# A change to a kernel

A Trainium2 kernel in raw Bass. Each change is traced through the code before it is run; then its result is given, and at the end why.

## The inputs

From the reference program:

~~~python
D_MODEL = 1024
BATCH = 1
SEQ = 128
DEPTH = 2
DEC_BATCH = 1
DEC_SEQ = 512
PAST_LEN = 128
GRID_W = 64
HEAD_DIM = 64
MLA_HEADS = 6
MLA_Q_LORA = 256
MLA_KV_LORA = 128
MLA_NOPE = 64
MLA_ROPE = 32
MLA_V = 64
NA_HEADS = 4
NA_WIN_ROWS = 8
NA_WIN_COLS = 16
GQA_HEADS = 6
GQA_KV_HEADS = 2
MIX_W = MLA_HEADS * MLA_V + NA_HEADS * HEAD_DIM + GQA_HEADS * HEAD_DIM
D_FF = -(-8 * D_MODEL // (3 * 256)) * 256
ROPE_THETA = 10000.0
Q_BLOCK = 128
EPS = 1e-6
NEG_INF = -1e30
OFF_CKV = MLA_Q_LORA
OFF_KROPE = OFF_CKV + MLA_KV_LORA
OFF_NA = OFF_KROPE + MLA_ROPE
OFF_GQA = OFF_NA + 3 * NA_HEADS * HEAD_DIM
OFF_GK = OFF_GQA + GQA_HEADS * HEAD_DIM
OFF_GV = OFF_GK + GQA_KV_HEADS * HEAD_DIM
IN_COLS = OFF_GV + GQA_KV_HEADS * HEAD_DIM
kernel_name = 'hybrid_mla_natten_gqa_diffusion_step'
~~~

The reference program's inputs, by name, type and shape:

~~~text
x_prompt: float32 [1, 128, 1024]
x_sample: float32 [1, 512, 1024]
cache_mla_ckv: float32 [1, 2, 128, 128]
cache_mla_krope: float32 [1, 2, 128, 32]
cache_na_k: float32 [1, 2, 128, 4, 64]
cache_na_v: float32 [1, 2, 128, 4, 64]
cache_gqa_k: float32 [1, 2, 128, 2, 64]
cache_gqa_v: float32 [1, 2, 128, 2, 64]
c: float32 [1, 1024]
c_ctx: float32 [1024]
w_ada: float32 [2, 1024, 6144]
b_ada: float32 [2, 6144]
norm_mix_g: float32 [2, 1024]
norm_ffn_g: float32 [2, 1024]
w_in: float32 [2, 1024, 1824]
mla_q_norm_g: float32 [2, 256]
mla_kv_norm_g: float32 [2, 128]
w_q_up: float32 [2, 256, 576]
w_kv_up: float32 [2, 128, 768]
na_rpb: float32 [2, 4, 15, 31]
gqa_q_norm_g: float32 [2, 64]
gqa_k_norm_g: float32 [2, 64]
w_out: float32 [2, 1024, 1024]
w_gate: float32 [2, 1024, 2816]
w_up: float32 [2, 1024, 2816]
w_down: float32 [2, 2816, 1024]
final_norm_g: float32 [1024]
~~~

## The kernel

This version passes the check below. Parts that the changes do not touch are left out, as marked.

~~~python
from contextlib import ExitStack
import concourse.bass as bass
from concourse import mybir
F32 = mybir.dt.float32
F32R = mybir.dt.float32r
ALU = mybir.AluOpType
ACT = mybir.ActivationFunctionType
AX = mybir.AxisListType
P = 128
DM = 1024
KD = DM // P
LAT, CTX, T = 512, 128, 640
HALF = T // 2
NT = T // P
DEPTH = 2
EPS = 1e-6
GRID_W, ROWS = 64, 8
OFF_CKV, OFF_KR, OFF_NA = 256, 384, 416
# ... lines 19 to 21 left out
G_V = OFF_G + 512
IN_COLS = G_V + 128
IC = 8
ICW = IN_COLS // IC
QW = 576
FF = 2816
# ... lines 28 to 35 stand in the diff
HD_SCALE = 0.125
HEADS = [("na", h) for h in range(4)] + [("mla", h) for h in range(6)] + [("gqa", h) for h in range(6)]
PAIR_TILE = [3, 4, 0, 1, 2, 5, 6, 7]
NH = len(HEADS)
NP = NH // 2
UNITS = 5 * NH
# ... lines 42 to 101 left out
MISC_AT = {s: n for n, s in enumerate(MISC)}
# ... lines 103 to 109 stand in the diff
def v_at(pair):
    return pair if pair < 2 else pair - 3
def last_t_of(g):
    return T_AT[("T", g, 4)]
def build(nc, a, out):
    ctx = ExitStack()
    with ctx:
        def sem(name):
            return ctx.enter_context(nc.semaphore(name))
# ... lines 119 to 130 stand in the diff
        qn_g = sb("qn_g", [P, DEPTH, 2])
# ... lines 132 to 137 left out
        stat = sb("stat", [P, NT, 10])
# ... lines 139 to 146 left out
        rinv = sb("rinv", [P, UNITS])
# ... lines 148 to 153 left out
        s1.close()
        hT = sb("hT", [P, KD, 2, T], F32R)
        s2 = ExitStack()
# ... lines 157 to 163 stand in the diff
        sl = sb("sl", [P, 2, HALF], F32, s3)
        mm = sb("mm", [P, 2, HALF], F32, s3)
        wo_raw = sb("wo_raw", [P, 2, KD, P], F32, s3)
        wo = sb("wo", [P, 2, 2, KD, P], F32R, s3)
        dw_raw = sb("dw_raw", [P, 2, DM], F32, s3)
        s3.close()
        z = sb("z", [P, NT, IN_COLS])
        qm = sb("qm", [P, NT, QW])
        sb("z_end", [P, 32])
# ... lines 173 to 178 stand in the diff
        s4.close()
        s5 = ExitStack()
        gw_raw = sb("gw_raw", [P, 2, KD, 256], F32, s5)
        gw = sb("gw", [P, 2, 2, KD, 256], F32R, s5)
        dw = sb("dw", [P, 2, 2, DM], F32R, s5)
        s5.close()
        V = sb("V", [P, 2, 2, 6, 192], F32R)
        K = sb("K", [P, 2, 2, KEYS], F32R)
        Q = sb("Q", [P, 2, 2, T], F32R)
# ... lines 188 to 193 stand in the diff
        const_in = sem("const_in")
# ... lines 195 to 204 stand in the diff
        ss_done = sem("ss_done")
# ... lines 206 to 212 left out
        wi_in = [sem(f"wi_in{i}") for i in range(2)]
        wi_hi = sem("wi_hi")
# ... lines 215 to 221 stand in the diff
        cstat = sem("cstat")
        cstat_ms = sem("cstat_ms")
# ... lines 224 to 248 left out
        max_ready = sem("max_ready")
        exp_done = sem("exp_done")
        rinv_ready = sem("rinv_ready")
        p_ready = sem("p_ready")
        pT_ps = sem("pT_ps")
        pT_hi = sem("pT_hi")
        pT_ready = sem("pT_ready")
        pv_done = sem("pv_done")
# ... lines 257 to 271 left out
        mm_ready = sem("mm_ready")
# ... lines 273 to 278 stand in the diff
        passed_pe = sem("passed_pe")
        passed_sc = sem("passed_sc")
        passed_po = sem("passed_po")
        y_out = sem("y_out")
        XD = KD + FB * KD
        def settled(eng, passed):
            eng.sem_inc(passed, 1)
# ... lines 286 to 289 left out
        def v_sources(g, q):
            kind, h = HEADS[g]
            pair = g // 2
            res = []
            for slot in range(2):
                c0 = NA_V + 64 * (h + slot) if kind == "na" else G_V + 64 * ((h + slot) // 3)
                cc = 64 * (h + slot) if kind == "na" else 64 * ((h + slot) // 3)
                cache = vc_na if kind == "na" else vc_g
                d0 = 128 * slot
# ... lines 299 to 314 stand in the diff
            for w in in_flight(u, 2):
                ve.wait_ge(exp_done, l * UNITS + w + 1)
                ve.reciprocal(rinv[:, w:w + 1], rsum[:, w:w + 1]).then_inc(rinv_ready, 1)
        def norm_unit(po, l, u):
            g, i = u // 5, u % 5
            kind = HEADS[g][0]
            if i == 4:
                t = probs_p[:, g % 2, :]
            elif kind == "na":
                t = probs[:, g % 2, i, 0:(NA_M[i][1] - NA_M[i][0] + 2) * P]
            else:
                t = probs[:, g % 2, i, :]
            po.wait_ge(rinv_ready, l * UNITS + u + 1)
            settled(po, passed_po)
# ... lines 329 to 352 stand in the diff
                    sp.dma_start(kc_na[64 * r:64 * r + 64], a["na_kT"][l]).then_inc(small_in, 16)
                    sp.dma_start(kc_g[64 * r:64 * r + 64], a["g_kT"][l]).then_inc(small_in, 16)
                sp.dma_start(kc_mla[:], a["ckvT"][l]).then_inc(small_in, 16)
# ... lines 356 to 370 stand in the diff
                    sp.dma_start(out[name][l], z[:, tile, c0:c0 + w]).then_inc(kv_out, 16)
# ... lines 372 to 379 stand in the diff
                sp.wait_ge(misc_done, l * NM + NM)
# ... lines 381 to 406 left out
        def _(pe):
            def split_mm(dst, lh, ll, rh, rl, start, stop):
# ... lines 409 to 421 stand in the diff
                    m = pe.matmul(ps[:, j, 0:HALF], ones[:], sq[:, k % 2, j * HALF:(j + 1) * HALF],
                                  start=k == 0, stop=k == KD - 1, skip_group_check=True)
                m.then_inc(ss_done, 1)
            prev7 = [None]
            def take7(l):
                done, per_layer, n = prev7[0]
                pe.wait_ge(done, l * per_layer + n)
            def misc_step(l, what, g):
# ... lines 430 to 466 left out
                else:
                    tiles = [0, 1, 2, 3] if what == "Va" else [4, 5]
                    for n, t in enumerate(tiles):
                        k0 = {4: 640, 5: LAT}.get(t, t * P)
                        src = [wkv[:, q, h * P:(h + 2) * P].rearrange("p (a b) -> p a b", a=2)[:, :, 64:P] for q in range(2)]
                        m = split_mm(ps[:, 7, n * P:(n + 1) * P], ckvT[:, 0, k0:k0 + P], ckvT[:, 1, k0:k0 + P],
# ... lines 473 to 489 stand in the diff
                        n = c * NT + t
                        if c == 0 and t == 0:
                            for k in range(KD):
                                pe.wait_ge(h_ready, l * 2 * KD + k + 1)
                                m = split_mm(ps[:, 0, 0:ICW], hT[:, k, 0, 0:P], hT[:, k, 1, 0:P],
# ... lines 495 to 497 left out
                        if n >= 6:
                            pe.wait_ge(z_done, l * IC * NT + n - 5)
                        for k in range(KD):
                            m = split_mm(ps[:, n % 6, 0:ICW], hT[:, k, 0, t * P:(t + 1) * P], hT[:, k, 1, t * P:(t + 1) * P],
# ... lines 502 to 508 stand in the diff
# ... lines 509 to 532 left out
                for s in SCHED:
                    if s[0] == "S":
                        _, g, i = s
# ... lines 536 to 551 left out
                        for n, (bank, c0, w, k0) in enumerate(parts):
                            dst = ps[:, bank, c0:c0 + w]
# ... lines 554 to 557 left out
                            else:
                                pe.matmul(dst, Q[:, gb, 0, qs], K[:, gb, 0, k0:k0 + w], start=first, stop=False,
                                          skip_group_check=True)
# ... lines 561 to 568 stand in the diff
                        n = T_AT[s]
                        if mt == 0:
                            pe.wait_ge(p_ready, l * UNITS + 5 * g + 4)
                        if n >= 2:
                            pe.wait_ge(pT_ready, l * TS + n - 1)
                        a0, a1 = na_range(mt) if kind == "na" else (0, 3)
# ... lines 575 to 583 left out
                        def pv(g=g, mt=mt, n=n, a0=a0, a1=a1):
                            pair, slot = g // 2, g % 2
                            if slot == 0 and mt == 0:
                                if kind_of_pair(pair) == "mla":
                                    pe.wait_ge(misc_done, l * NM + MISC_AT[("Vb", 2 * pair)] + 1)
                                else:
                                    pe.wait_ge(v_ready, l * NV + v_at(pair) + 1)
                                if pair > 0:
                                    pe.wait_ge(o_ready, l * NP + pair)
# ... lines 593 to 596 left out
                            m = split_mm(ps[:, 6, cols], lh, ll, pT[:, n % 2, 0, cols], pT[:, n % 2, 1, cols],
                                         slot == 0 and mt == 0, False)
                            m.then_inc(pv_done, 1)
                        pending.append(pv)
                    elif s[0] == "TP":
                        pair = s[1]
                        n = T_AT[s]
                        pe.wait_ge(p_ready, l * UNITS + 10 * pair + 10)
                        pe.wait_ge(pT_ready, l * TS + n - 1)
                        for slot in range(2):
                            m = pe.transpose(ps[:, 4 + n % 2, slot * P:(slot + 1) * P], probs_p[:, slot, :], ident[:])
                        m.then_inc(pT_ps, 1)
                        flush()
                        def pvp(pair=pair, n=n):
# ... lines 611 to 625 left out
                for o in range(KD):
# ... lines 627 to 634 stand in the diff
                            m = split_mm(ps[:, 2 + 2 * (o % 3) + j, 0:HALF], wo[:, o % 2, 0, k, :], wo[:, o % 2, 1, k, :],
# ... lines 636 to 684 left out
        def _(sc):
# ... lines 686 to 712 left out
            def misc_hi_part(l, what, g):
# ... lines 714 to 735 left out
                else:
                    pair = g // 2
                    if what == "Va" and pair >= 2:
                        sc.wait_ge(pv_done, l * TS + T_AT[("TP", pair - 2)] + 1)
                    t0, n = (0, 4) if what == "Va" else (4, 2)
                    dst = v_slots(pair, 0, t0, n)
                    i = sc.activation(dst, ps[:, 7, 0:n * P].rearrange("p (t a b) -> p t a b", t=n, a=2), ACT.Copy)
                i.then_inc(misc_hi, 1)
            def exponentials(l, u):
# ... lines 745 to 747 left out
                sc.wait_ge(max_ready, l * UNITS + u + 1)
                if i == 0 and g >= 2:
                    sc.wait_ge(pT_ps, l * TS + last_t_of(g - 2) + 1)
                if i == 4:
                    if g >= 2:
                        sc.wait_ge(pT_ps, l * TS + T_AT[("TP", g // 2 - 1)] + 1)
                    src, dst = ps[:, bk, 0:P], probs_p[:, g % 2, :]
                elif kind == "na":
                    w = (NA_M[i][1] - NA_M[i][0] + 2) * P
                    src, dst = ps[:, bk, 0:w], probs[:, g % 2, i, 0:w]
                else:
# ... lines 759 to 772 stand in the diff
                    if c >= 2:
# ... lines 774 to 779 stand in the diff
                    for t in range(NT):
# ... lines 781 to 797 stand in the diff
                        sc.activation(stat[:, :, 0:2], stat[:, :, 0:2], ACT.Sqrt).then_inc(cstat_rms, 1)
                sc.wait_ge(z_done, l * IC * NT + IC * NT)
# ... lines 800 to 802 left out
                for e in range(4):
# ... lines 804 to 807 left out
                    if e < 2:
                        sc.activation(cqT[:, e, 0, 0:LAT], ps[:, e, :], ACT.Copy, scale=qn_g[:, l, e:e + 1]).then_inc(cT_hi, 1)
# ... lines 810 to 823 left out
                for s in SCHED:
# ... lines 825 to 827 left out
                    elif s[0] in ("T", "TP"):
# ... lines 829 to 837 left out
                        sc.activation(pT[:, n % 2, 0, c0:c1], ps[:, 4 + n % 2, c0:c1], ACT.Copy).then_inc(pT_hi, 1)
                    elif s[0] == "OUT":
                        pair = s[1]
                        o = PAIR_TILE[pair]
                        sc.wait_ge(pv_done, l * TS + T_AT[("TP", pair)] + 1)
                        sc.activation(hT[:, o, 0, 0:LAT], ps[:, 6, :], ACT.Copy)
                        sc.activation(hT[:, o, 0, LAT:T], ps[:, 7, 0:P], ACT.Copy).then_inc(o_hi, 1)
                    elif s[0] == "C":
                        cached_keys(l, s[1])
# ... lines 847 to 852 stand in the diff
# ... lines 853 to 855 left out
                        sc.activation(ztmp[:], z[:, t, OFF_G:G_V], ACT.Square).then_inc(gsq, 1)
                    elif s[0] == "GR":
                        sc.wait_ge(cstat_ms, 2 * l + 2)
                        sc.activation(stat[:, :, 2:10], stat[:, :, 2:10], ACT.Sqrt).then_inc(cstat_rms, 1)
                    elif s[0] == "V":
                        g = s[1]
                        pair = g // 2
                        if pair >= 2:
                            sc.wait_ge(pv_done, l * TS + T_AT[("TP", pair - 2)] + 1)
# ... lines 865 to 903 left out
            for k in range(KD):
                if k >= 2:
                    sc.wait_ge(ss_done, DEPTH * 2 * KD + k - 1)
                sc.activation(sq[:, k % 2], x[:, k], ACT.Square).then_inc(sq_ready, 1)
            rms(DEPTH * 2 + 1)
        @block.vector
        def _(ve):
            def f(t):
                return t.bitcast(F32)
# ... lines 913 to 923 stand in the diff
            def mean_square(n, ss):
                ve.wait_ge(ss_done, ss)
                ve.tensor_scalar(rstd[:].rearrange("p (a b) -> p a b", a=2), ps[:, 0:2, 0:HALF], 1.0 / DM, EPS,
                                 ALU.mult, ALU.add).then_inc(ms_ready, 1)
                ve.wait_ge(rms_ready, n)
                ve.reciprocal(rstd[:], rstd[:]).then_inc(rstd_ready, 1)
            def modulated(l, nrm):
                base = l * 2 * KD + nrm * KD
                for k in range(KD):
                    ve.wait_ge(tn_ready, base + k + 1)
                    if k == 0:
                        ve.wait_ge(coef_done, 2 * l + nrm + 1)
# ... lines 936 to 952 left out
            def cached_keys(l, g):
                kind, h = HEADS[g]
                gb = g % 2
                if kind == "na":
                    n, src, r = g, kc_na[0:64, h, :], slice(0, 64)
                elif kind == "gqa":
                    n, src, r = g - 4, kc_g[0:64, h // 3, :], slice(0, 64)
                elif h < 2:
                    n, src, r = g, kc_pe[64:96, :], slice(64, 96)
# ... lines 962 to 967 left out
            def misc_lo_part(l, what, g):
# ... lines 969 to 971 left out
                if what in ("Qa", "Qb"):
                    c0, c1 = (0, LAT) if what == "Qa" else (LAT, T)
                    if kind == "mla":
                        r, dst, scale = slice(0, 96), Q[0:96, gb, 1, c0:c1], MLA_SCALE
                    else:
                        r, dst, scale = slice(0, 64), Q[64:P, gb, 0, c0:c1], HD_SCALE
# ... lines 978 to 990 left out
                else:
                    pair = g // 2
                    t0, n = (0, 4) if what == "Va" else (4, 2)
# ... lines 994 to 1007 stand in the diff
                    lo(wi[:, c % 2, 1], wi_raw[:, c % 2], wi[:, c % 2, 0]).then_inc(wi_ready, 1)
                wi_split(0)
                wi_split(1)
# ... lines 1011 to 1019 stand in the diff
                ve.wait_ge(cstat_rms, 2 * l + 1)
                ve.reciprocal(stat[:, :, 0:2], stat[:, :, 0:2]).then_inc(cstat, 1)
                ve.wait_ge(cstat, 2 * l + 1)
                ve.wait_ge(small_in, (l + 1) * 160)
                for t in range(NT):
                    ve.tensor_scalar(z[:, t, 0:256], z[:, t, 0:256], stat[:, t, 0:1], None, ALU.mult)
                    ve.scalar_tensor_tensor(out=z[:, t, OFF_CKV:OFF_KR], in0=z[:, t, OFF_CKV:OFF_KR],
                                            scalar=stat[:, t, 1:2], in1=kv_g[:], op0=ALU.mult, op1=ALU.mult).then_inc(c_norm, 1)
                cached_keys(l, 0)
                misc_lo_part(l, "Ka", 0)
                for e in range(4):
                    if e == 2:
                        misc_lo_part(l, "Qa", 0)
                    ve.wait_ge(cT_hi, l * 4 + e + 1)
                    if e < 2:
                        ve.scalar_tensor_tensor(out=cqT[:, e, 1, 0:LAT], in0=ps[:, e, :], scalar=qn_g[:, l, e:e + 1],
                                                in1=f(cqT[:, e, 0, 0:LAT]), op0=ALU.mult, op1=ALU.subtract).then_inc(cT_ready, 1)
# ... lines 1037 to 1047 left out
                for s in SCHED:
                    if s[0] == "S":
                        _, g, i = s
                        kind = HEADS[g][0]
# ... lines 1052 to 1061 stand in the diff
                            w = (NA_M[i][1] - NA_M[i][0] + 1) * P
                            if i == 0:
                                ve.wait_ge(bias_ready, l * 4 + g + 1)
                            ve.tensor_tensor(ps[:, bk, 0:w], ps[:, bk, 0:w], bias_h[:, g % 2, NA_OFF[i]:NA_OFF[i] + w],
                                             ALU.add).then_inc(biased, 1)
                            ve.wait_ge(biased, l * 16 + 4 * g + i + 1)
                            src = ps[:, bk, 0:w + P]
                        else:
                            src = ps[:, bk:bk + 2, 0:HALF]
# ... lines 1071 to 1082 left out
                    elif s[0] == "OUT":
                        pair = s[1]
# ... lines 1085 to 1164 left out
        def _(po):
            def rotate(own, n, d, view, cos, sin, tmp):
# ... lines 1167 to 1174 left out
                po.tensor_tensor(view, view, cos.unsqueeze(1).broadcast_to([P, n, d]), ALU.mult).then_inc(pool_own, 1)
                po.wait_ge(pool_own, own + 3)
                return po.tensor_tensor(view, view, tmp, ALU.add)
            OWN = 3 * 12
            po.memset(ones[:], 1.0).then_inc(ones_set, 1)
            def modulated(base, n):
                po.wait_ge(rstd_ready, n)
                for k in range(KD):
                    if k >= 2:
                        po.wait_ge(h_ready, base + k - 1)
                    po.tensor_tensor(tn[:, k % 2], x[:, k], rstd[:], ALU.mult).then_inc(tn_ready, 1)
            def window(l, h):
# ... lines 1187 to 1194 stand in the diff
                settled(po, passed_po)
                zeros = V[:, 0, 0, 0, 64:P].bitcast(F32)
                po.memset(bass.AP(tensor=zeros.tensor, offset=zeros.offset, ap=[list(zeros.ap[0]), [192, 24], [1, 64]]),
                          0.0).then_inc(vz_done, 1)
                turned = 0
                for s in SCHED:
                    if s[0] == "BM":
                        h = s[1]
                        po.wait_ge(win_in, 16 * (4 * l + h + 1))
                        if h >= 2:
                            po.wait_ge(max_ready, l * UNITS + 5 * (h - 1))
                        for n in range(4):
# ... lines 1207 to 1210 left out
                            src = bass.AP(tensor=w.tensor, offset=w.offset + WIN - 1 - 15 * kc0,
# ... lines 1212 to 1220 left out
                    elif s[0] in ("KR", "QR"):
                        t = s[1]
                        if t == 0 and s[0] == "KR":
                            po.wait_ge(kv_out, l * 64 + 64)
                        if t == 0 and s[0] == "QR":
                            po.wait_ge(qm_done, l * 2 * NT + 2 * NT)
                        if turned:
                            po.wait_ge(q_roped, l * 8 + turned)
# ... lines 1229 to 1232 left out
                        tmp = rstd[:, 0:32 * n].rearrange("p (h d) -> p h d", h=n)
                        rotate(l * OWN + 3 * turned, n, 32, view, rope[:, t, 0, 64:96], rope[:, t, 1, 64:96],
                               tmp).then_inc(q_roped, 1)
                        turned += 1
                    elif s[0] == "S":
                        for u in in_flight(S_AT[s], 2):
                            norm_unit(po, l, u)
                    elif s[0] == "GZ" and s[1] < 4:
                        t = s[1]
                        po.wait_ge(g_norm, l * NT + t + 1)
                        view = z[:, t, OFF_G:G_V].rearrange("p (h d) -> p h d", h=8)
                        tmp = ztmp[:].rearrange("p (h d) -> p h d", h=8)
                        if t:
                            po.wait_ge(g_roped, l * 4 + t)
                        rotate(l * OWN + 24 + 3 * t, 8, 64, view, rope[:, t, 0, 0:64], rope[:, t, 1, 0:64], tmp).then_inc(g_roped, 1)
                        po.wait_ge(g_roped, l * 4 + t + 1)
                po.wait_ge(coef_done, 2 * l + 2)
# ... lines 1250 to 1272 left out
    return rope, mask, np.eye(P, dtype=np.float32)
def kernel(**inputs):
# ... lines 1275 to 1280 left out
    xs = g["x_sample"][0].reshape(ROWS, GRID_W, DM).transpose(1, 0, 2).reshape(LAT, DM)
    rpb = np.pad(g["na_rpb"].transpose(0, 1, 3, 2), ((0, 0), (0, 0), (16, 16), (0, 0)))
    rpb = rpb.reshape(DEPTH, 4, 63 * 15)[:, :, ::-1]
# ... lines 1284 to 1290 stand in the diff
        "qn_g": feat(g["mla_q_norm_g"]).transpose(2, 0, 1),
        "kv_g": g["mla_kv_norm_g"],
        "g8": np.concatenate([np.tile(g["gqa_q_norm_g"], (1, 6)), np.tile(g["gqa_k_norm_g"], (1, 2))], 1),
# ... lines 1294 to 1297 left out
        "g_kT": g["cache_gqa_k"][0].transpose(0, 3, 2, 1),
# ... lines 1299 to 1305 stand in the diff
            "o_nav": (DEPTH, P, 256), "o_gk": (DEPTH, P, P), "o_gv": (DEPTH, P, P)}
    nc = bacc.Bacc("TRN2", target_bir_lowering=False, num_devices=1)
    arrays = {k: np.ascontiguousarray(v) for k, v in arrays.items()}
# ... lines 1309 to 1318 left out
~~~

## The check

Each version is built for the chip and then run in the instruction-level simulator with its race detector on. The run must end, and the outputs must be finite and agree with the reference within bounds. A version can fail by a data race, a semaphore race, a deadlock, NaN or inf, wrong values, a read of memory that it has not written, or a refusal by the build. The simulator fills memory that was never written with NaN and refuses most reads of bytes that still belong to an earlier tile.

## Change 1, to the kernel above

~~~diff
--- before.py
+++ after.py
@@ -28,8 +28,14 @@
 FB = FF // 256
 NADA = 48
 ADA1 = 16
-ADA_RING = 2
-ADA_RING1 = 10
+POOL_ADA1 = [2, 5, 8, 11, 14]
+POOL_ADA2 = [t for t in range(ADA1, NADA) if (t - ADA1) % 16 % 2 and (t - ADA1) % 16 < 15]
+DVE_ADA1 = [t for t in range(ADA1) if t not in POOL_ADA1]
+DVE_ADA2 = [t for t in range(ADA1, NADA) if t not in POOL_ADA2]
+DVE_RING1, DVE_RING2, POOL_RING = 7, 2, 2
+PSUMS = 2 * (len(POOL_ADA1) + len(POOL_ADA2))
+DVE_GROUP = 3
+POOL_GROUP = 2
 KEYS = 768
 WIN = 713
 MLA_SCALE = 96.0 ** -0.5
@@ -103,7 +109,6 @@
 NM = len(MISC)
 T_AT = {s: n for n, s in enumerate([s for s in SCHED if s[0] in ("T", "TP")])}
 S_AT = {s: n for n, s in enumerate([s for s in SCHED if s[0] == "S"])}
-ADA_AT = {2 * n: t for n, t in enumerate(range(ADA1, NADA))}
 NV = 5
 def kind_of_pair(pair):
     return HEADS[2 * pair][0]
@@ -119,12 +124,10 @@
         def sb(name, shape, dt=F32, scope=ctx):
             return scope.enter_context(nc.sbuf_tensor(name, shape, dt))
         x = sb("x", [P, KD, T])
-        ada_w = sb("ada_w", [P, ADA_RING, KD, P])
+        ada_w = sb("ada_w", [P, DVE_RING2, DM])
         mod = sb("mod", [P, NADA, 2])
         coef = sb("coef", [P, 2, KD, 2])
         rstd = sb("rstd", [P, T])
-        cond = sb("cond", [P, KD, 2])
-        silu_c = sb("silu_c", [P, KD, 2])
         b_ada = sb("b_ada", [P, DEPTH, NADA])
         norm_g = sb("norm_g", [P, DEPTH, 2, KD])
         fin_g = sb("fin_g", [P, KD])
@@ -157,7 +160,9 @@
         sq = sb("sq", [P, 2, T], F32, s2)
         tn = sb("tn", [P, 2, T], F32, s2)
         hf = sb("hf", [P, T], F32, s2)
-        ada_w1 = sb("ada_w1", [P, ADA_RING1 - ADA_RING, KD, P], F32, s2)
+        ada_w1 = sb("ada_w1", [P, DVE_RING1 - DVE_RING2, DM], F32, s2)
+        sb("pad_z", [P, NT * IN_COLS - 5 * T - (DVE_RING1 - DVE_RING2) * DM], F32, s2)
+        ada_wp = sb("ada_wp", [P, POOL_RING, DM], F32, s2)
         s2.close()
         s3 = ExitStack()
         act = sb("act", [P, 2, 2, T], F32R, s3)
@@ -173,6 +178,9 @@
         s4 = ExitStack()
         wi_raw = sb("wi_raw", [P, 2, KD, ICW], F32, s4)
         wi = sb("wi", [P, 2, 2, KD, ICW], F32R, s4)
+        s6 = ExitStack()
+        silu_c = sb("silu_c", [P, 2, DM], F32, s6)
+        s6.close()
         cqT = sb("cqT", [P, 2, 2, T], F32R, s4)
         wq_raw = sb("wq_raw", [P, 2, QW], F32, s4)
         wq = sb("wq", [P, 2, 2, QW], F32R, s4)
@@ -188,6 +196,9 @@
         pT = sb("pT", [P, 2, 2, 512], F32R)
         probs = sb("probs", [P, 2, 4, T])
         probs_p = sb("probs_p", [P, 2, P])
+        s7 = ExitStack()
+        product = sb("product", [P, DM], F32, s7)
+        s7.close()
         ztmp = sb("ztmp", [P, 512])
         wkv_raw = sb("wkv_raw", [P, KEYS])
         ps = ctx.enter_context(nc.psum_tensor("ps", [P, 8, 512], F32))
@@ -195,10 +206,14 @@
         x_in = sem("x_in")
         small_in = sem("small_in")
         ones_set = sem("ones_set")
+        cond_in = sem("cond_in")
         silu_done = sem("silu_done")
-        ada_in = [sem(f"ada_in{i}") for i in range(ADA_RING)]
-        ada_in1 = [sem(f"ada_in1_{i}") for i in range(ADA_RING1)]
-        ada_ps = sem("ada_ps")
+        dve_in1 = [sem(f"dve_in1_{i}") for i in range(DVE_RING1)]
+        dve_in2 = [sem(f"dve_in2_{i}") for i in range(DVE_RING2)]
+        pool_in = [sem(f"pool_in{i}") for i in range(POOL_RING)]
+        dve_dot = sem("dve_dot")
+        product_ready = sem("product_ready")
+        product_summed = sem("product_summed")
         ada_done = sem("ada_done")
         coef_done = sem("coef_done")
         sq_ready = sem("sq_ready")
@@ -215,7 +230,8 @@
         wi_ready = sem("wi_ready")
         z_ps = sem("z_ps")
         z_done = sem("z_done")
-        wqk_in = sem("wqk_in")
+        wq_in = sem("wq_in")
+        wkv_in = sem("wkv_in")
         wqk_hi = sem("wqk_hi")
         wq_ready = sem("wq_ready")
         wkv_ready = sem("wkv_ready")
@@ -273,6 +289,7 @@
         act_hi = sem("act_hi")
         act_ready = sem("act_ready")
         dve_own = sem("dve_own")
+        junk_written = sem("junk_written")
         pool_own = sem("pool_own")
         act_own = sem("act_own")
         y_ready = sem("y_ready")
@@ -299,16 +316,19 @@
                 res.append((V[:, pair % 2, q, 0:NT, d0:d0 + 64], z[:, 0:NT, c0:c0 + 64], V[:, pair % 2, 0, 0:NT, d0:d0 + 64]))
                 res.append((V[:, pair % 2, q, 5, d0:d0 + 64], cache[:, cc:cc + 64], V[:, pair % 2, 0, 5, d0:d0 + 64]))
             return res
-        def ada_slot(t):
-            if t < ADA1:
-                slot = t % ADA_RING1
-                per_layer = len(range(slot, ADA1, ADA_RING1))
-                where = ada_w[:, slot] if slot < ADA_RING else ada_w1[:, slot - ADA_RING]
-                return where, ada_in1[slot], lambda l: 16 * (l * per_layer + t // ADA_RING1 + 1)
-            return (ada_w[:, t % ADA_RING], ada_in[t % ADA_RING],
-                    lambda l: 16 * (l * ((NADA - ADA1) // ADA_RING) + (t - ADA1) // ADA_RING + 1))
-        def ada_out(t):
-            return ps[:, 6 + t % 2, 0:2] if t < ADA1 else ps[:, 1, HALF:HALF + 2]
+        def dve_slot(t):
+            tiles, ring, arrived = (DVE_ADA1, DVE_RING1, dve_in1) if t < ADA1 else (DVE_ADA2, DVE_RING2, dve_in2)
+            n = tiles.index(t)
+            slot = n % ring
+            per_layer = len(range(slot, len(tiles), ring))
+            where = ada_w[:, slot] if slot < DVE_RING2 else ada_w1[:, slot - DVE_RING2]
+            return where, arrived[slot], lambda l: 16 * (l * per_layer + n // ring + 1)
+        def pool_slot(t):
+            tiles = POOL_ADA1 + POOL_ADA2
+            n = tiles.index(t)
+            slot = n % POOL_RING
+            per_layer = len(range(slot, len(tiles), POOL_RING))
+            return ada_wp[:, slot], pool_in[slot], lambda l: 16 * (l * per_layer + n // POOL_RING + 1), n
         def in_flight(u, lag):
             return ([u - lag] if u >= lag else []) + (list(range(UNITS - lag, UNITS)) if u == UNITS - 1 else [])
         def reciprocals(ve, l, u):
@@ -329,24 +349,39 @@
             po.tensor_scalar(t, t, rinv[:, u:u + 1], None, ALU.mult).then_inc(p_ready, 1)
         @block.sync
         def _(sp):
-            for dst, src in ((cond, a["cond"]), (b_ada, a["b_ada"]), (norm_g, a["norm_g"]), (fin_g, a["fin_g"]),
+            for dst, src in ((b_ada, a["b_ada"]), (norm_g, a["norm_g"]), (fin_g, a["fin_g"]),
                              (qn_g, a["qn_g"]), (rope, a["rope"]), (mask, a["mask"]), (ident, a["ident"])):
                 sp.dma_start(dst[:], src).then_inc(const_in, 16)
             for k in range(KD):
                 sp.dma_start(x[:, k, :], a["x"][k * P:(k + 1) * P, :]).then_inc(x_in, 16)
             def ada_load(l, t):
-                if t < ADA1:
-                    if t >= ADA_RING1:
-                        sp.wait_ge(ada_ps, l * NADA + t - ADA_RING1 + 1)
+                if t in POOL_ADA1 + POOL_ADA2:
+                    dst, arrived, _, n = pool_slot(t)
+                    if n >= POOL_RING:
+                        sp.wait_ge(product_summed, l * PSUMS + 2 * (n - POOL_RING) + 2)
+                elif t < ADA1:
+                    dst, arrived, _ = dve_slot(t)
+                    n = DVE_ADA1.index(t)
+                    if n >= DVE_RING1:
+                        sp.wait_ge(dve_dot, l * (NADA - PSUMS // 2) + n - DVE_RING1 + 1)
                 else:
-                    sp.wait_ge(ada_ps, l * NADA + t - ADA_RING + 1)
-                dst, arrived, _ = ada_slot(t)
-                sp.dma_start(dst, a["w_ada"][l, :, t * P:(t + 1) * P]
-                             .rearrange("(k p) n -> p k n", p=P)).then_inc(arrived, 16)
+                    dst, arrived, _ = dve_slot(t)
+                    n = len(DVE_ADA1) + DVE_ADA2.index(t)
+                    sp.wait_ge(dve_dot, l * (NADA - PSUMS // 2) + n - DVE_RING2 + 1)
+                sp.dma_start(dst, a["w_adaT"][l, t * P:(t + 1) * P, :]).then_inc(arrived, 16)
+            def wi_load(l, c):
+                if c >= 2:
+                    sp.wait_ge(wi_ready, l * IC + c - 1)
+                sp.dma_start(wi_raw[:, c % 2], a["w_in"][l, :, c * ICW:(c + 1) * ICW]
+                             .rearrange("(k p) n -> p k n", p=P)).then_inc(wi_in[c % 2], 16)
             with sp.Fori(0, DEPTH) as l:
                 sp.wait_ge(x_done, l * XD + 1)
-                for t in range(ADA_RING1):
+                sp.dma_start(silu_c[:], a["cond"].unsqueeze(0).broadcast_to([P, 2, DM])).then_inc(cond_in, 16)
+                for t in range(ADA1):
                     ada_load(l, t)
+                    if t == 8:
+                        wi_load(l, 0)
+                wi_load(l, 1)
                 sp.dma_start(kv_g[:], a["kv_g"][bass.ts(l, 1), :].to_broadcast([P, P])).then_inc(small_in, 16)
                 sp.dma_start(g8[:], a["g8"][bass.ts(l, 1), :].to_broadcast([P, 512])).then_inc(small_in, 16)
                 for r in range(2):
@@ -356,15 +391,17 @@
                 sp.dma_start(kc_pe[64:96, :], a["krT"][l]).then_inc(small_in, 16)
                 sp.dma_start(vc_na[:], a["na_v"][l]).then_inc(small_in, 16)
                 sp.dma_start(vc_g[:], a["g_v"][l]).then_inc(small_in, 16)
-                for t in range(ADA_RING1, ADA1):
-                    ada_load(l, t)
-                for c in range(IC):
+                for c in range(1, IC):
+                    if c + 1 < IC:
+                        wi_load(l, c + 1)
                     if c >= 2:
-                        sp.wait_ge(wi_ready, l * IC + c - 1)
-                    sp.dma_start(wi_raw[:, c % 2], a["w_in"][l, :, c * ICW:(c + 1) * ICW]
-                                 .rearrange("(k p) n -> p k n", p=P)).then_inc(wi_in[c % 2], 16)
-                sp.dma_start(wq_raw[:], a["w_q_up"][l].rearrange("(k p) n -> p k n", p=P)).then_inc(wqk_in, 16)
-                sp.dma_start(wkv_raw[:], a["w_kv_up"][l]).then_inc(wqk_in, 16)
+                        for t in DVE_ADA2[DVE_GROUP * (c - 2):DVE_GROUP * (c - 1)]:
+                            ada_load(l, t)
+                    for t in POOL_ADA2[POOL_GROUP * (c - 1):POOL_GROUP * c]:
+                        ada_load(l, t)
+                sp.dma_start(wq_raw[:], a["w_q_up"][l].rearrange("(k p) n -> p k n", p=P)).then_inc(wq_in, 16)
+                sp.wait_ge(product_summed, (l + 1) * PSUMS)
+                sp.dma_start(wkv_raw[:], a["w_kv_up"][l]).then_inc(wkv_in, 16)
                 tile = NT - 1
                 sp.wait_ge(z_done, l * IC * NT + IC * NT)
                 for name, c0, w in (("o_kr", OFF_KR, 32), ("o_nak", NA_K, 256), ("o_nav", NA_V, 256), ("o_gv", G_V, P)):
@@ -372,8 +409,6 @@
                 sp.wait_ge(c_norm, l * NT + NT)
                 sp.dma_start(out["o_ckv"][l], z[:, tile, OFF_CKV:OFF_KR]).then_inc(norm_out, 16)
                 for s in SCHED:
-                    if s[0] == "S" and S_AT[s] in ADA_AT:
-                        ada_load(l, ADA_AT[S_AT[s]])
                     if s[0] == "GZ" and s[1] == NT - 1:
                         sp.wait_ge(g_norm, l * NT + NT)
                         sp.dma_start(out["o_gk"][l], z[:, tile, G_K:G_V]).then_inc(norm_out, 16)
@@ -409,13 +444,6 @@
                 pe.matmul(dst, lh, rh, start=start, stop=False, skip_group_check=True)
                 pe.matmul(dst, lh, rl, start=False, stop=False, skip_group_check=True)
                 return pe.matmul(dst, ll, rh, start=False, stop=stop, skip_group_check=True)
-            def ada_tile(l, t):
-                w, arrived, count = ada_slot(t)
-                pe.wait_ge(arrived, count(l))
-                for k in range(KD):
-                    m = pe.matmul(ada_out(t), w[:, k, :], silu_c[:, k, :],
-                                  start=k == 0, stop=k == KD - 1)
-                m.then_inc(ada_ps, 1)
             def sum_squares(base, k):
                 pe.wait_ge(sq_ready, base + k + 1)
                 for j in range(2):
@@ -473,17 +501,12 @@
                                      src[0], src[1], True, True)
                 m.then_inc(misc_ps, 1)
                 prev7[0] = (misc_done, NM, MISC_AT[(what, g)] + 1)
-            pe.wait_ge(silu_done, 1)
             pe.wait_ge(ones_set, 1)
-            pe.wait_ge(const_in, 16 * 8)
+            pe.wait_ge(const_in, 16 * 7)
             with pe.Fori(0, DEPTH) as l:
                 pe.wait_ge(x_done, l * XD + 1)
                 for k in range(KD):
                     sum_squares(l * 2 * KD, k)
-                for t in range(ADA1):
-                    if t >= 2:
-                        pe.wait_ge(ada_done, l * NADA + t - 1)
-                    ada_tile(l, t)
                 for c in range(IC):
                     pe.wait_ge(wi_ready, l * IC + c + 1)
                     for t in range(NT):
@@ -502,7 +525,7 @@
                                          wi[:, c % 2, 0, k, :], wi[:, c % 2, 1, k, :], k == 0, k == KD - 1)
                         m.then_inc(z_ps, 1)
                 pe.wait_ge(z_done, l * IC * NT + IC * NT)
-                prev7[0] = (ada_done, NADA, ADA1)
+                prev7[0] = (ada_done, 2, 2)
                 misc_step(l, "Ka", 0)
                 pe.wait_ge(c_norm, l * NT + NT)
                 for e in range(3):
@@ -561,8 +584,6 @@
                                 m = pe.matmul(dst, Q[:, gb, 0, qs], K[:, gb, 1, k0:k0 + w], start=False, stop=True,
                                               skip_group_check=True)
                         m.then_inc(s_ready, 1)
-                        if u in ADA_AT:
-                            ada_tile(l, ADA_AT[u])
                     elif s[0] == "T":
                         _, g, mt = s
                         kind = HEADS[g][0]
@@ -627,8 +648,6 @@
                     pe.wait_ge(wo_ready, l * KD + o + 1)
                     if o >= 3:
                         pe.wait_ge(x_done, l * XD + 1 + o - 2)
-                    elif o == 0:
-                        pe.wait_ge(ada_done, l * NADA + NADA)
                     for j in range(2):
                         for k in range(KD):
                             cols = slice(j * HALF, (j + 1) * HALF)
@@ -759,14 +778,23 @@
                     src = ps[:, bk:bk + 2, 0:HALF]
                     dst = probs[:, g % 2, i, :].rearrange("p (a b) -> p a b", a=2)
                 sc.activation(dst, src, ACT.Exp, bias=negmax[:, u:u + 1], accum_out=rsum[:, u:u + 1]).then_inc(exp_done, 1)
-            sc.wait_ge(const_in, 16 * 8)
-            sc.activation(silu_c[:], cond[:], ACT.Silu).then_inc(silu_done, 1)
+            sc.wait_ge(const_in, 16 * 7)
+            def sum_product(l, n, q):
+                t = (POOL_ADA1 + POOL_ADA2)[n]
+                v = ada_wp[:, n % POOL_RING] if q else product[:]
+                sc.wait_ge(product_ready, l * PSUMS + 2 * n + q + 1)
+                sc.activation(v, v, ACT.Copy, accum_out=mod[:, t, q:q + 1]).then_inc(product_summed, 1)
             with sc.Fori(0, DEPTH) as l:
+                sc.wait_ge(cond_in, 16 * l + 16)
+                sc.activation(silu_c[:], silu_c[:], ACT.Silu).then_inc(silu_done, 1)
                 for k in range(KD):
                     sc.wait_ge(x_done, l * XD + 1)
                     if k >= 2:
                         sc.wait_ge(ss_done, l * 2 * KD + k - 1)
                     sc.activation(sq[:, k % 2], x[:, k], ACT.Square).then_inc(sq_ready, 1)
+                for n in range(2):
+                    sum_product(l, n, 0)
+                    sum_product(l, n, 1)
                 rms(l * 2 + 1)
                 def wi_split(c):
                     sc.wait_ge(wi_in[c % 2], 16 * (l * (IC // 2) + c // 2 + 1))
@@ -774,6 +802,9 @@
                         sc.wait_ge(z_ps, l * IC * NT + (c - 1) * NT)
                     sc.activation(wi[:, c % 2, 0], wi_raw[:, c % 2], ACT.Copy).then_inc(wi_hi, 1)
                 wi_split(0)
+                for n in range(2, len(POOL_ADA1)):
+                    sum_product(l, n, 0)
+                    sum_product(l, n, 1)
                 wi_split(1)
                 modulated(l, 0)
                 for c in range(IC):
@@ -781,17 +812,19 @@
                         n = c * NT + t
                         sc.wait_ge(z_ps, l * IC * NT + n + 1)
                         sc.activation(z[:, t, c * ICW:(c + 1) * ICW], ps[:, n % 6, 0:ICW], ACT.Copy).then_inc(z_done, 1)
+                        if c >= 1 and t < 2 * POOL_GROUP:
+                            sum_product(l, len(POOL_ADA1) + POOL_GROUP * (c - 1) + t // 2, t % 2)
                     if c + 2 < IC:
                         wi_split(c + 2)
                     if c == 3:
-                        sc.wait_ge(wqk_in, 32 * l + 32)
+                        sc.wait_ge(wq_in, 16 * l + 16)
                         sc.activation(wq[:, :, 0, :], wq_raw[:], ACT.Copy).then_inc(wqk_hi, 1)
                     if c == 5:
                         sc.wait_ge(z_done, l * IC * NT + 2 * NT)
                         for t in range(NT):
-                            sc.activation(ztmp[:, 0:256], z[:, t, 0:256], ACT.Square, accum_out=stat[:, t, 0:1]).then_inc(act_own, 1)
+                            sc.activation(rstd[:, 0:256], z[:, t, 0:256], ACT.Square, accum_out=stat[:, t, 0:1]).then_inc(act_own, 1)
                             sc.wait_ge(act_own, l * 2 * NT + 2 * t + 1)
-                            i = sc.activation(ztmp[:, 0:P], z[:, t, OFF_CKV:OFF_KR], ACT.Square, accum_out=stat[:, t, 1:2])
+                            i = sc.activation(rstd[:, 0:P], z[:, t, OFF_CKV:OFF_KR], ACT.Square, accum_out=stat[:, t, 1:2])
                             i.then_inc(act_own, 1)
                             sc.wait_ge(act_own, l * 2 * NT + 2 * t + 2)
                         sc.wait_ge(cstat_ms, 2 * l + 1)
@@ -847,6 +880,8 @@
                     elif s[0] == "M":
                         misc_hi_part(l, *s[1:])
                     elif s[0] == "WK":
+                        sc.wait_ge(wkv_in, 16 * l + 16)
+                        settled(sc, passed_sc)
                         sc.activation(wkv[:, 0], wkv_raw[:], ACT.Copy).then_inc(wqk_hi, 1)
                         sc.activation(ckvT[:, 0, LAT:640], kc_mla[:], ACT.Copy).then_inc(wqk_hi, 1)
                     elif s[0] == "GS":
@@ -913,11 +948,25 @@
             def lo(dst, src, hi):
                 return ve.tensor_tensor(dst, src, f(hi), ALU.subtract)
             def ada(l, t):
-                ve.wait_ge(ada_ps, l * NADA + t + 1)
-                ve.tensor_scalar(mod[:, t, :], ada_out(t), b_ada[:, l, t:t + 1], None, ALU.add).then_inc(ada_done, 1)
+                w, arrived, count = dve_slot(t)
+                ve.wait_ge(arrived, count(l))
+                junk = ps[:, 6:8, :].rearrange("p a b -> p (a b)")
+                for q in range(2):
+                    own = 2 * (l * (NADA - PSUMS // 2) + (DVE_ADA1 + DVE_ADA2).index(t)) + q
+                    if q or t:
+                        ve.wait_ge(junk_written, own)
+                    i = ve.scalar_tensor_tensor(out=junk, in0=w, scalar=1.0, in1=silu_c[:, q], op0=ALU.mult,
+                                                op1=ALU.mult, accum_out=mod[:, t, q:q + 1])
+                    i.then_inc(junk_written, 1)
+                ve.sem_inc(dve_dot, 1)
+            def ada_bias(l, t0, t1, summed):
+                ve.wait_ge(product_summed, l * PSUMS + summed)
+                ve.wait_ge(junk_written, 2 * (l * (NADA - PSUMS // 2) + len([t for t in DVE_ADA1 + DVE_ADA2 if t < t1])))
+                ve.tensor_tensor(mod[:, t0:t1, :], mod[:, t0:t1, :],
+                                 b_ada[:, l, t0:t1].unsqueeze(2).broadcast_to([P, t1 - t0, 2]), ALU.add).then_inc(ada_done, 1)
             def coefs(l, nrm):
                 t0 = 24 * nrm + 8
-                ve.wait_ge(ada_done, l * NADA + t0 + KD)
+                ve.wait_ge(ada_done, 2 * l + nrm + 1)
                 ve.scalar_tensor_tensor(out=coef[:, nrm], in0=mod[:, t0:t0 + KD, :], scalar=1.0,
                                         in1=norm_g[:, l, nrm, :].unsqueeze(2).broadcast_to([P, KD, 2]),
                                         op0=ALU.add, op1=ALU.mult).then_inc(coef_done, 1)
@@ -994,14 +1043,18 @@
                     src = ps[:, 7, 0:n * P].rearrange("p (t a b) -> p t a b", t=n, a=2)
                     i = lo(v_slots(pair, 1, t0, n), src, v_slots(pair, 0, t0, n))
                 i.then_inc(misc_done, 1)
-            ve.wait_ge(const_in, 16 * 8)
+            ve.wait_ge(const_in, 16 * 7)
             ve.wait_ge(x_in, 16 * KD)
             ve.sem_inc(x_done, 1)
             ve.sem_inc(act_ready, 1)
             with ve.Fori(0, DEPTH) as l:
+                ve.wait_ge(silu_done, l + 1)
+                for t in DVE_ADA1[:6]:
+                    ada(l, t)
                 mean_square(2 * l + 1, l * 2 * KD + KD)
-                for t in range(ADA1):
+                for t in DVE_ADA1[6:]:
                     ada(l, t)
+                ada_bias(l, 0, ADA1, 2 * len(POOL_ADA1))
                 coefs(l, 0)
                 def wi_split(c):
                     ve.wait_ge(wi_hi, l * IC + c + 1)
@@ -1011,9 +1064,13 @@
                 modulated(l, 0)
                 for c in range(2, IC):
                     wi_split(c)
+                    for t in DVE_ADA2[DVE_GROUP * (c - 2):DVE_GROUP * (c - 1)]:
+                        ada(l, t)
                     if c == 5:
                         ve.wait_ge(wqk_hi, 3 * l + 1)
                         lo(wq[:, :, 1, :], wq_raw[:], wq[:, :, 0, :]).then_inc(wq_ready, 1)
+                ada_bias(l, ADA1, NADA, PSUMS)
+                coefs(l, 1)
                 ve.wait_ge(act_own, (l + 1) * 2 * NT)
                 ve.tensor_scalar(stat[:, :, 0:1], stat[:, :, 0:1], 1.0 / 256, EPS, ALU.mult, ALU.add)
                 ve.tensor_scalar(stat[:, :, 1:2], stat[:, :, 1:2], 1.0 / P, EPS, ALU.mult, ALU.add).then_inc(cstat_ms, 1)
@@ -1052,10 +1109,6 @@
                         u = S_AT[s]
                         bk = 2 * (u % 2)
                         ve.wait_ge(s_ready, l * UNITS + u + 1)
-                        if u in ADA_AT:
-                            ada(l, ADA_AT[u])
-                            if ADA_AT[u] == 24 + 15:
-                                coefs(l, 1)
                         if i == 4:
                             src = ps[:, bk, 0:P]
                         elif kind == "na":
@@ -1187,8 +1240,22 @@
                 v = a["rpb"][l, h, :]
                 src = bass.AP(tensor=v.tensor, offset=v.offset, ap=[[15, 16], [1, 8], [1, WIN]])
                 po.dma_start(win[:, 0:WIN], src).then_inc(win_in, 16)
+            def ada(l, t):
+                w, arrived, count, n = pool_slot(t)
+                po.wait_ge(arrived, count(l))
+                if n:
+                    po.wait_ge(product_summed, l * PSUMS + 2 * n - 1)
+                settled(po, passed_po)
+                po.tensor_tensor(product[:], w, silu_c[:, 0], ALU.mult).then_inc(product_ready, 1)
+                po.wait_ge(product_ready, l * PSUMS + 2 * n + 1)
+                po.tensor_tensor(w, w, silu_c[:, 1], ALU.mult).then_inc(product_ready, 1)
             with po.Fori(0, DEPTH) as l:
+                po.wait_ge(silu_done, l + 1)
+                for t in POOL_ADA1:
+                    ada(l, t)
                 modulated(l * 2 * KD, 2 * l + 1)
+                for t in POOL_ADA2:
+                    ada(l, t)
                 po.wait_ge(z_done, l * IC * NT + IC * NT)
                 window(l, 0)
                 po.wait_ge(wi_ready, l * IC + IC)
@@ -1284,7 +1351,7 @@
     feat = lambda v: v.reshape(*v.shape[:-1], -1, P)
     arrays = {
         "x": np.concatenate([xs, g["x_prompt"][0]], 0).T,
-        "cond": np.stack([feat(g["c"][0]), feat(g["c_ctx"])], -1).transpose(1, 0, 2),
+        "cond": np.stack([g["c"][0], g["c_ctx"]]),
         "b_ada": feat(g["b_ada"]).transpose(2, 0, 1),
         "norm_g": np.stack([feat(g["norm_mix_g"]), feat(g["norm_ffn_g"])], 1).transpose(3, 0, 1, 2),
         "fin_g": feat(g["final_norm_g"]).T,
@@ -1299,7 +1366,7 @@
         "na_v": g["cache_na_v"][0].reshape(DEPTH, P, 256),
         "g_v": g["cache_gqa_v"][0].reshape(DEPTH, P, P),
         "rpb": rpb,
-        "w_ada": g["w_ada"], "w_in": g["w_in"], "w_q_up": g["w_q_up"], "w_kv_up": g["w_kv_up"],
+        "w_adaT": g["w_ada"].transpose(0, 2, 1), "w_in": g["w_in"], "w_q_up": g["w_q_up"], "w_kv_up": g["w_kv_up"],
         "w_out": g["w_out"], "w_gate": g["w_gate"], "w_up": g["w_up"], "w_down": g["w_down"],
     }
     outs = {"o_y": (DM, T), "o_ckv": (DEPTH, P, P), "o_kr": (DEPTH, P, 32), "o_nak": (DEPTH, P, 256),
~~~

### Trace

1. The hunks, in order.
 - Constants: the ada tiles are split between Pool (POOL_ADA1, POOL_ADA2) and Vector; PSUMS is 2·(pool tiles); ADA_AT goes.
 - SBUF: `ada_w` becomes [P,2,1024]. `cond` goes. `ada_w1` holds 5 slots in s2, then `pad_z`, then `ada_wp` (2 slots). `silu_c` [P,2,1024] sits in s6, under `cqT`. `product` [P,1024] sits in s7, under `ztmp` and `wkv_raw`.
 - Semaphores: `ada_ps` goes; `cond_in`, `dve_in*`, `pool_in`, `dve_dot`, `product_ready`, `product_summed`, `junk_written` come; `wqk_in` is split.
 - Sync: silu_c loaded per layer, loads reordered, `wkv_raw` gated on `product_summed`.
 - PE: ada matmuls and their waits go.
 - Scalar: Silu per layer, `sum_product`, scratch moved from `ztmp` to `rstd`, `wkv_in` wait.
 - Vector: dot products with output in PSUM banks 6 and 7, `ada_bias`, `coefs(l,1)` moved early.
 - Pool: products. Host: `w_adaT`, `cond`.

2. Counts. POOL_ADA1 has 5. For POOL_ADA2, residues 1,3,...,13 give 7 per 16 tiles, so 14. PSUMS = 38. DVE_ADA1 has 11, DVE_ADA2 has 32−14 = 18, total 29 = 48−19. Vector consumes DVE_ADA2 in groups of 3 at c=2..7: 6·3 = 18. Pool groups of 2 at c=1..7: 14. Scalar: c=1..7, t=0..3 gives n = 5+2(c−1)+{0,1}, last n = 18. All agree.

3. Ring counts across layers. DVE_ADA1 over 7 slots: slots 0–3 get 2, slots 4–6 get 1; `16*(l*per_layer + n//ring + 1)` follows. DVE_ADA2 over 2 slots: 9 each, on separate semaphores. Pool: 19 over 2 slots gives 10 and 9; n=18 in slot 0 waits 16·10. At layer 1 n=0 waits 16·11. Correct.

4. Reuse of slots. Is `ada_w[:,0]` overwritten too early? DVE_ADA2 n=0 has index 11 and waits dve_dot ≥ 11−2+1 = 10, i.e. tile indices 0..9 done. Slots 0 and 1 in phase 1 were used by n=0,1,7,8; index 8 is the ninth, so covered if `dve_dot` marks completion. `ve.sem_inc(dve_dot, 1)` follows two dots without a wait on `junk_written` for the second. The Trainium skill's PSUM page says a sequencer-only increment can fire before prior engine work completes. So with threshold 10, the tenth inc can precede completion of index 9, but index 9's second dot was issued only after its first finished, and its first waited for `own`, all of index 8. Count 10 is one more than slot 1 needs (9). For n=1: waits 11, slot 1 last used by index 8: needs 9. For n=2: index 13, waits 12; previous user is index 11, needing exactly 12. Here the increment for index 11 stands behind its second dot without a completion wait.

5. Does anything else cover that dot's read of `w`? In `ada`, the increment is a separate `ve.sem_inc`, whereas `settled(eng, passed)` is also an `eng.sem_inc`, used in passing code before a next instruction. There `ve.sem_inc(x_done, 1)` likewise stands alone. Whether `sem_inc` on an engine is drain-like or a sequencer nop is not printed. Compare `settled(po, passed_po)` after a wait, before a Pool op: it serves to make earlier waits visible to the engine's own order, which suggests an engine-ordered instruction. The question stays open; the same pattern for phase 1: index 7 (n=7) waits `n - 7 + 1` = 1, index 0 exactly. So every load relies on it.

6. Same-layer order around Vector's dots. `if q or t:` skips the wait only for t=0, q=0. At layer 1 that skips waiting for own=58, but `ada_bias` in layer 0 waited for all 58. Junk then goes to banks 6 and 7, which layer 0's users held: Vector dots in layer 1 start after `silu_done ≥ l+1`, whose load waits `x_done ≥ l*XD+1`... For l=1 that is XD+1 = all of layer 0's x updates, ordered behind PE's last use. Within the layer, bank 7 is used by misc, and bank 6 by PE only later, after `prev7[0] = (ada_done, 2, 2)`, i.e. both biases done, the second after all junk. Scalar's z reads use banks 0..5. `mean_square` uses banks 0,1. No conflict.

7. Operand legality. `junk` is [128,1024] float32 over two banks; inputs `w` and `silu_c` both in SBUF starting at partition 0, one output in PSUM, 4-byte. Pool touches SBUF only. The accumulate output is two instructions by the Trainium skill's Vector page, but completion is on the instruction.

8. Overlays, `ada_wp` first. `ada_w1` covers five slots after 5·T words (sq 2T, tn 2T, hf T), then pad up to NT·IN_COLS, so `ada_wp` lies past z, over `qm` (5·576 = 2880 words) for 2048 words. z is written while Pool products run, disjoint by the pad. `qm` is written after wq work and misc, and `wkv` follows `product_summed`; qm's writer (left-out lines) stands after z_done, and Scalar performs the last sum in c=7 before z_done's last. The last sum is n=18 q=1 at t=3, issued before t=4's z copy; Vector `ada_bias` also waits PSUMS. PE's `c_norm` follows that on Vector. Covered. `ada_w1` under z: z's first write at c=0 requires h_ready, from modulated, after `ada_bias(l,0,ADA1)`, which waited on junk for all tiles <16. Closed. In layer 1 both rings reload after x_done; `mm`, `wo_raw`, `wo` and `dw_raw` in s3 lie in the same bytes and are consumed before x final.

9. `silu_c` under `cqT` etc. `s6` begins after `wi`; `cqT` is 2560 words, so `silu_c`'s 2048 words lie inside `cqT`. `cqT` is first written by Scalar at cT_hi after PE's transposes, which wait `c_norm`, after Vector's `ada_bias` (all dots and all sums). Layer 1's load waits for x_done; the s5 gw buffers may also cover it, done with FFN before the last x. Layer 0's load waits for x_done≥1. Does anything other than x_done, such as `dw` reads, finish later? x's last add follows them.

10. `product` under `ztmp` (512) and `wkv_raw` (first 512 of 768). Writers: Scalar's Squares used `ztmp` at c==5 while Pool products run; these move to `rstd[:, 0:256]`. Is `rstd` still read then? Pool's `modulated` multiplies by `rstd`, done before h_ready, before z. `wkv_raw` waits all 38 sums. `ztmp` later in GS follows. `product` in layer 1: layer-0 `wkv_raw` and ztmp readers long done. Closed.

11. Pool's product handoff: q=0 waits `product_summed ≥ l·38 + 2n−1`, i.e. sum (n−1,0) done, freeing `product`. At n=0 of layer 1 the last layer's is closed by x_done. `sum_product(q=1)` writes `ada_wp` in place; the reload waits 2(n−2)+2 sums. Scalar sums at n<2 come before `rms`; PE's sum_squares only need sq. Pool then does its five tiles before `modulated`, which waits rstd; Scalar's remaining sums n=2..4 follow wi_split(0), needing only wi_in. Sync loads t=8, whose predecessor waits are t=8 → pool n=2 wait 2 sums; then t=9 (DVE index 6), wi_load(0), fine. t=10 is DVE index 7, waits dve_dot 1; t=14 pool n=4 waits sum 6, i.e. n=2 by Scalar after wi_split(0), whose load was already issued. `modulated` on Scalar follows wi_split(1), loaded after t=15. No cycle.

12. Phase 2 cycle test. Sync at c=1: wi_load(2) waits wi_ready 1; pool tiles n=5,6 wait sums of n=3,4. At c=2: wi_load(3) waits wi_ready 2; DVE loads index 11..13 wait 10, 11, 12: index 11's own load came first. Pool n=7 waits sum n=5, done at Scalar c=1. Vector at c=2 runs wi_split(2), then dots. Scalar c=1 z copies need PE, needing wi_ready 2: ready. Scalar `wq_in` at c==3, but wq_raw is loaded after Sync's c=7 loop, which waits pool n=17, needing sums n=15 at Scalar c=6! Sync at c=7 loads n = 17,18, each waiting 2(n−2)+2 sums: n=16 is summed at c=6. Scalar at the end of c=3 waits `wq_in ≥ 16*l+16`, before its c=4 sums.

13. That is followed exactly: Scalar stalls at c=3 having summed n ≤ 5+2·2+1 = 10. Sync at c=5 loads POOL_ADA2[8:10], n=13,14; n=13 needs the sums of n=11, issued only at Scalar c=4. Sync therefore stops before `wq_raw`, and Scalar waits for `wq_in`.

14. The wq load stands after the `for c in range(1, IC)` loop at loop indentation, and it is not printed earlier. Even without sums, wi_load(7) at c=6 waits wi_ready 6, needing wi_split(5) from Scalar after the end of c=3: `c + 2 = 5` is issued just before that wait, so this part is reachable. In the old code, with 8 chunk loads waiting at most wi_ready 6, the c==3 wait was satisfiable. The sums add the new edge that closes the cycle: Sync n=13 → sum n=11 → Scalar c=4 → wq_in → Sync.

15. Forecast: the cycle is certain on every schedule in layer 0. The `dve_dot` increment is only a possible race, resting on an unprinted builder rule, though it would be met earlier. Pool itself waits on `arrived` for n=13, Vector on wi_hi 7. The run is expected to stop with Sync, Scalar, PE, Vector and Pool all waiting.

Verdict before the run: it deadlocks (chance of passing: 4 in 100).

### Result

The version failed with a data race.

~~~text
RaceCondition: Single-core race (core 0)
WRITE(ada_w) without proper synchronization with prior op READ(ada_w) which is DVE instruction #2, but this WRITE is only synchronized with DVE instructions through #1. The current op is SDMA packets on HWDGE queue of SP (qSPDynamicHW) engines 0,1,2,3,4,5,6,7,8,9,10,11,12,13,14,15 (#27 on engine 0).
Prior Instruction I-6865 : DVE TensorScalarPtr wait:S[junk_written]>=R[DVE_tmp_6862] out=[dt.float32@ps_set+3072:[[4096, 128], [1, 1024]], dt.float32@mod_set+1:[[96, 128], [1, 1]]] in=[dt.float32@ada_w_set:[[2048, 128], [1, 1024]], 1, dt.float32@silu_c_set+1024:[[2048, 128], [1, 1024]]] op0=AluOpType.mult reverse0=False op1=AluOpType.mult reverse1=False apply_transpose=False is_tensor_scalar_addr=False is_scalar_tensor_tensor=True is_tensor_tensor_scan=False negate_second_output=False  update:S[junk_written]++1
Current Instruction I-147 :  SP DMACopy out=[dt.float32@ada_w_set:[[2048, 128], [1, 1024]], R64[SP_bcreg0_lo:SP_bcreg0_hi]] in=[dt.float32@in_w_adaT_set:R[SP_tmp_145][[1024, 128], [1, 1024]], R64[SP_bcreg0_lo:SP_bcreg0_hi]] queue=qSPDynamicHW mode=Copy oob_is_err=True cce_op=AluOpType.bypass single_packet=False ant_dge_precooked=True  update:S[dve_in1_0]+=16
~~~

## Trying a fix

Step 4 found it: DVE #2 is tile 0's second dot, reading `ada_w` and raising `junk_written`; `ve.sem_inc(dve_dot, 1)` does not await it, so the SP reload is ordered only through #1. Completion must precede that increment. Steps 12 to 14's `wq_in` cycle also needs mending.

~~~diff
--- before.py
+++ after.py
@@ -400,5 +400,6 @@
                     for t in POOL_ADA2[POOL_GROUP * (c - 1):POOL_GROUP * c]:
                         ada_load(l, t)
-                sp.dma_start(wq_raw[:], a["w_q_up"][l].rearrange("(k p) n -> p k n", p=P)).then_inc(wq_in, 16)
+                    if c == 3:
+                        sp.dma_start(wq_raw[:], a["w_q_up"][l].rearrange("(k p) n -> p k n", p=P)).then_inc(wq_in, 16)
                 sp.wait_ge(product_summed, (l + 1) * PSUMS)
                 sp.dma_start(wkv_raw[:], a["w_kv_up"][l]).then_inc(wkv_in, 16)
@@ -959,4 +960,5 @@
                                                 op1=ALU.mult, accum_out=mod[:, t, q:q + 1])
                     i.then_inc(junk_written, 1)
+                ve.wait_ge(junk_written, own + 1)
                 ve.sem_inc(dve_dot, 1)
             def ada_bias(l, t0, t1, summed):
@@ -1070,9 +1072,9 @@
                         ve.wait_ge(wqk_hi, 3 * l + 1)
                         lo(wq[:, :, 1, :], wq_raw[:], wq[:, :, 0, :]).then_inc(wq_ready, 1)
-                ada_bias(l, ADA1, NADA, PSUMS)
-                coefs(l, 1)
                 ve.wait_ge(act_own, (l + 1) * 2 * NT)
                 ve.tensor_scalar(stat[:, :, 0:1], stat[:, :, 0:1], 1.0 / 256, EPS, ALU.mult, ALU.add)
                 ve.tensor_scalar(stat[:, :, 1:2], stat[:, :, 1:2], 1.0 / P, EPS, ALU.mult, ALU.add).then_inc(cstat_ms, 1)
+                ada_bias(l, ADA1, NADA, PSUMS)
+                coefs(l, 1)
                 ve.wait_ge(cstat_rms, 2 * l + 1)
                 ve.reciprocal(stat[:, :, 0:2], stat[:, :, 0:2]).then_inc(cstat, 1)
~~~

The wait `own + 1` counts the second dot before `dve_dot` rises. Loading `wq_raw` at Sync's c=3 opens the `wq_in` cycle. Another cycle lay behind it: Scalar awaits `cstat_ms` at c=5, while `ada_bias` ahead of it awaited sums from c=6 and c=7; the bias now follows `cstat_ms` yet precedes `c_norm`, so `silu_c` stays protected. No space is added. The risk is another overlay race in the left-out lines. Chance of passing: 70 in 100.

The patched version passed the check.

The pass confirms that awaiting the second dot cures the race; the version was not run on a chip. The two deadlock mends rest on recounted code: no run showed either cycle, and none tested those hunks alone. Between tiles the next dot waited for that count already. At a group's end Vector gives up issuing its next instruction behind the dot still running, except before `ada_bias(l, 0, ADA1, ...)`, which waits for that count itself. The split of the ada tiles is kept, and no other printed increment needs this mend.

## Why change 1 failed

What decides the race is the Trainium skill's PSUM page: an increment on a sequencer instruction can fire once earlier work is dispatched, while one attached to the engine instruction fires on completion. Before the change, `m.then_inc(ada_ps, 1)` stood on the last matmul that read a slot. On a chip the DMA could overwrite the weights under the dot and give wrong modulation values; the skill's Vector page lists a semaphore op among those the sequencer handles alone.

The trace in hindsight. Step 4 reached the line and the missing wait; step 5 then left it open, guessing from `settled` that `sem_inc` might be drain-like. Step 15 ranked it as only possible, although it is met at the first ring reuse. The PSUM page cited in step 4 settles it. Step 5's "every load relies on it" is also false: DVE_ADA2 n=0 waits for 10 and needs 8, and n=1 waits for 11 and needs 9.

The cycle of steps 12–14 stands in the failing version's code, though the race ended the run before it could show. The patched version loads `wq_raw` at Sync's c == 3, so lacks it. Step 15 names two of the waits in that cycle wrongly. Vector would stop at c == 5 on `ve.wait_ge(wqk_hi, 3 * l + 1)`, before `wi_hi` 7. Pool would stop in n=12 on `product_summed` ≥ 23, with 22 sums made, before it asks for the arrival of n=13. Step 11 also misorders Sync: `wi_load(l, 0)` follows t=8 directly and precedes t=9, which does no harm.

No step visited a second cycle, also shown by no run: at c == 5 Scalar waits for `cstat_ms`, which Vector gave only after `ada_bias(l, ADA1, NADA, PSUMS)`, needing Scalar's sums of c=6 and c=7. The patched version puts `ada_bias` and `coefs(l, 1)` behind the `cstat_ms` work. There they still precede `c_norm`, on which step 9's argument for `silu_c` rests.

To carry over. Where a change frees a DMA ring slot, check that the increment is attached to the last engine instruction that reads the slot or to a later one of the same engine, or stands behind a wait, or on or behind an explicit drain, that covers that read's completion. A standalone `sem_inc` issued after that instruction counts only what an earlier wait or an explicit drain had already completed.
